# A change to a kernel

A Trainium2 kernel in raw Bass for eight cores. Each change is traced through the code before it is run; then its result is given, and at the end why.

## The inputs

From the reference program:

~~~python
D_MODEL = 1024
BATCH = 4
SEQ = 8192
DEPTH = 1
N_META = 16
GLA_HEADS = 4
GLA_DK = D_MODEL // 2
GLA_DV = D_MODEL
GLA_DKH = GLA_DK // GLA_HEADS
GLA_DVH = GLA_DV // GLA_HEADS
GLA_RANK = 16
GATE_TAU = 16.0
CHUNK = 64
META_PAD = CHUNK - N_META
CONF_CH = D_MODEL
CONF_K = 31
D_FF = 2816
FFN_K = 3
IN_WIDTHS = (GLA_DK, GLA_DK, GLA_DV, GLA_DV, GLA_RANK, 2 * CONF_CH, D_MODEL, D_MODEL)
N_IN = sum(IN_WIDTHS)
RMS_EPS = 1e-6
LN_EPS = 1e-5
def setup_inputs(seed: int = 0) -> dict:
    key = jax.random.key(seed)
    ks = jax.random.split(key, 24)
    nrm = lambda k, shape, s: jax.random.normal(k, shape, jnp.float32) * s
    return {
        "x": nrm(ks[0], (BATCH, SEQ, D_MODEL), 1.0),
        "meta_tokens": nrm(ks[1], (N_META, D_MODEL), 1.0),
        "norm_mix_g": 1.0 + nrm(ks[2], (DEPTH, D_MODEL), 0.02),
        "w_in": nrm(ks[3], (DEPTH, D_MODEL, N_IN), D_MODEL ** -0.5),
        "w_alpha_up": nrm(ks[4], (DEPTH, GLA_RANK, GLA_DK), GLA_RANK ** -0.5),
        "b_alpha": nrm(ks[5], (DEPTH, GLA_DK), 0.1),
        "gla_norm_g": 1.0 + nrm(ks[6], (DEPTH, GLA_DV), 0.02),
        "w_gla_o": nrm(ks[7], (DEPTH, GLA_DV, D_MODEL), GLA_DV ** -0.5),
        "conf_dw_w": nrm(ks[8], (DEPTH, CONF_K, CONF_CH), CONF_K ** -0.5),
        "conf_dw_b": nrm(ks[9], (DEPTH, CONF_CH), 0.02),
        "conf_ln_g": 1.0 + nrm(ks[10], (DEPTH, CONF_CH), 0.02),
        "conf_ln_b": nrm(ks[11], (DEPTH, CONF_CH), 0.02),
        "w_conf_o": nrm(ks[12], (DEPTH, CONF_CH, D_MODEL), CONF_CH ** -0.5),
        "w_out": nrm(ks[13], (DEPTH, D_MODEL, D_MODEL), D_MODEL ** -0.5),
        "norm_ffn_g": 1.0 + nrm(ks[14], (DEPTH, D_MODEL), 0.02),
        "w_up": nrm(ks[15], (DEPTH, D_MODEL, 2 * D_FF), D_MODEL ** -0.5),
        "ffn_dw_w": nrm(ks[16], (DEPTH, FFN_K, D_FF), FFN_K ** -0.5),
        "ffn_dw_b": nrm(ks[17], (DEPTH, D_FF), 0.02),
        "w_down": nrm(ks[18], (DEPTH, D_FF, D_MODEL), D_FF ** -0.5),
        "final_norm_g": 1.0 + nrm(ks[19], (D_MODEL,), 0.02),
    }
~~~

## The kernel

This version passes the check below. Parts that the changes do not touch are left out, as marked.

~~~python
import numpy as np
from contextlib import ExitStack
import concourse.bass as bass
import concourse.mybir as mybir
from concourse.bass_utils import run_bass_kernel_spmd
F32 = mybir.dt.float32
BF16 = mybir.dt.bfloat16
AF = mybir.ActivationFunctionType
ALU = mybir.AluOpType
D = 1024
NB = 3
TTM = NB * 128
DFF = 2816
NFC = DFF // 128
CK = 31
HALO = CK - 1
N_IN = 7184
RMS_EPS = 1e-6
LN_EPS = 1e-5
NSLOT = 5
NPE_TAPS = 29
NPSUM = 8
R_FG, R_G1, R_GG, R_CB, R_LG, R_LB, R_G2, R_CW, R_BA, R_FF = 0, 1, 2, 3, 4, 5, 6, 7, 38, 39
NROW = 64
class Bank:
    def __init__(self, b, n):
        self.b = b
        self.n = n
class Banks:
    def __init__(self):
        self.nxt = 0
        self.held = set()
        self.count = [0] * NPSUM
        self.at = {}
    def take(self, *name, hold=False):
        while self.nxt in self.held:
            self.nxt = (self.nxt + 1) % NPSUM
        b = self.nxt
        self.nxt = (b + 1) % NPSUM
        if hold:
            self.held.add(b)
        u = Bank(b, self.count[b])
        self.count[b] += 1
        self.at[name] = u
        return u
    def free(self, u):
        self.held.discard(u.b)
def build_program(npre_blocks, nfull_blocks):
    nc = bass.Bass("TRN2", target_bir_lowering=False)
    dt = lambda name, shape, dtype, kind: nc.dram_tensor(name, shape, dtype, kind=kind).ap()
# ... lines 51 to 71 left out
    def ws_piece(W, c0, ncols=256):
        return (W[:, c0:c0 + ncols].rearrange("(k p) j -> p k j", p=128), 8, ncols)
    def as_piece(W, k0, nk, c0):
        return (W[k0 * 128:(k0 + nk) * 128, c0:c0 + 512].rearrange("(k p) j -> p k j", p=128), nk, 512)
    def add(name, spec):
        pid[name] = len(pieces)
        pieces.append(spec)
# ... lines 79 to 109 left out
    NP = len(pieces)
    wsc = nc.dram_tensor("wsc", [NP, 128, 2048], BF16, kind="Internal").ap()
# ... lines 112 to 117 left out
    NPRE = len(pre_nb)
    assert nfull_blocks % NB == 0
    NFULL = nfull_blocks // NB
    nbs = pre_nb + [NB] * NFULL
    blk0 = [sum(nbs[:g]) for g in range(len(nbs) + 1)]
    order = [pid[n] for _ in range(NPRE) for n in pre_names] + [pid[n] for _ in range(NFULL) for n in full_names]
    with ExitStack() as stack:
        sb = lambda name, shape, dtype: stack.enter_context(nc.sbuf_tensor(name, shape, dtype))
        sem = lambda name: stack.enter_context(nc.semaphore(name))
        hb = [sb(f"hb{i}", [128, NB, D], F32) for i in range(2)]
        xn = sb("xn", [128, NB, D], BF16)
        Fm = [sb(f"Fm{i}", [128, 8, TTM], BF16) for i in range(2)]
# ... lines 130 to 155 left out
        identb = sb("identb", [128, 128], BF16)
# ... lines 157 to 162 left out
        st_ss = sb("st_ss", [128, 16], F32)
# ... lines 164 to 166 left out
        psb = [stack.enter_context(nc.psum_tensor(f"ps{i}", [128, 512], F32)) for i in range(NPSUM)]
        filled = [sem(f"filled{i}") for i in range(NPSUM)]
        drained = [sem(f"drained{i}") for i in range(NPSUM)]
# ... lines 170 to 183 left out
        ss_done = sem("ss_done")
        ln_done = sem("ln_done")
        rstd_done = sem("rstd_done")
        xn_pre = sem("xn_pre")
        xn_done = sem("xn_done")
# ... lines 189 to 213 left out
        P = Banks()
        U = P.at
        piece_free = []
        def actT(m):
            if m < 8:
                return sg1[:, m, :]
            if m < 16:
                return sg2[:, m - 8, :]
            if m < 20:
                return qt[:, m - 16, :]
            return kt[:, m - 20, :]
        def y32(c):
            return ebt[:, c, :] if c < 4 else enbt[:, c - 4, :]
        def cv(c, r_):
            return colv[:, c, r_:r_ + 1]
        def ffv(m, v_):
            s_, c = divmod(m, 8)
            return cv(c, R_FF + v_ * 3 + s_)
# ... lines 232 to 237 left out
        for v_ in range(4):
# ... lines 239 to 242 left out
        CST = 16 * (3 + len(vrows))
        def full(*name):
            u = U[name]
            return filled[u.b], u.n + 1
        def empty(*name):
            u = U[name]
            return drained[u.b], u.n + 1
        def S_new(blk, h):
            return (S_done, 2 * blk + h // 2 + 1) if h % 2 == 0 else empty('dS', blk, h // 2)
        def tensor_program(pe):
            seq = {'i': 0}
            def piece(name):
                i = seq['i']
                assert order[i] == pid[name], (name, i)
                seq['i'] = i + 1
                _, k, j = pieces[pid[name]]
                pe.wait_ge(piece_in[i % NSLOT], 16 * (i // NSLOT + 1))
                return wsl[i % NSLOT][:, 0:k * j].rearrange("p (k j) -> p k j", k=k)
            def take(*name, hold=False):
                u = P.take(*name, hold=hold)
                if u.n:
                    pe.wait_ge(drained[u.b], u.n)
                return u
            def wait_drained(*name):
                u = U[name]
                pe.wait_ge(drained[u.b], u.n + 1)
            def ws_matmul(u, wp, jc, src, TT):
                for k in range(8):
                    ins = pe.matmul(psb[u.b][:, 0:TT], wp[:, k, jc * 128:(jc + 1) * 128], src[:, k, 0:TT],
                                    start=(k == 0), stop=(k == 7))
                ins.then_inc(filled[u.b], 1)
            def ws_piece_done(u):
                piece_free.append((filled[u.b], u.n + 1))
            halves = {'n': 0}
            def as_group(tag, g, names, srcf, nb, nks):
                us = [take(*tag, b, hold=True) for b in range(nb)]
                kbase = 0
                for pi, nm in enumerate(names):
                    wp = piece(nm)
                    nk = nks[pi]
                    last = pi == len(names) - 1
                    for b in range(nb):
                        for kk in range(nk):
                            kc = kbase + kk
                            src = srcf(kc, b)
                            ins = pe.matmul(psb[us[b].b][:, 0:512], src[:, b * 128:(b + 1) * 128], wp[:, kk, :],
                                            start=(kc == 0), stop=(last and kk == nk - 1))
                        if last:
                            ins.then_inc(filled[us[b].b], 1)
                    if last:
                        piece_free.append((filled[us[-1].b], us[-1].n + 1))
                    else:
                        ins.then_inc(half_read, 1)
                        halves['n'] += 1
                        piece_free.append((half_read, halves['n']))
                    kbase += nk
                for u in us:
                    P.free(u)
            def transposes(tag, g, nb, ready):
                for b in range(nb):
                    u = take(tag, g, b)
                    s_, v_ = ready(b)
                    pe.wait_ge(s_, v_)
                    pst = psb[u.b][:, :].bitcast(BF16)
                    for c in range(8):
                        ins = pe.transpose(pst[:, c * 128:(c + 1) * 128], xn[:, b, c * 128:(c + 1) * 128], identb[:, :])
                    ins.then_inc(filled[u.b], 1)
            def alpha_and_k(g, TT, nb):
                wp = piece('alr')
                u = take('alr', g)
                for b in range(nb):
                    wait_drained('tru', g, b)
                for k in range(8):
                    ins = pe.matmul(psb[u.b][0:16, 0:TT], wp[:, k, 0:16], Fm[0][:, k, 0:TT],
                                    start=(k == 0), stop=(k == 7))
                ins.then_inc(filled[u.b], 1)
                ws_piece_done(u)
                if g == 0:
                    pe.wait_ge(wau_in, 16)
                wait_drained('alr', g)
                for h in range(4):
                    u = take('z', g, h)
                    pe.matmul(psb[u.b][:, 0:TT], wau[:, h * 128:(h + 1) * 128], alr_sb[:, 0:TT],
                              start=True, stop=True).then_inc(filled[u.b], 1)
                for i in range(2):
                    wp = piece(('k', i))
                    for jc in range(2):
                        u = take('k', g, 2 * i + jc)
                        ws_matmul(u, wp, jc, Fm[0], TT)
                    ws_piece_done(u)
            def v_proj(g, nb):
                for gg in range(2):
                    as_group(('v', g, gg), gg, [('v', gg, 0), ('v', gg, 1)], lambda kc, b: Fm[0][:, kc, :], nb, [4, 4])
            def kT_block(g, b):
                blk = blk0[g] + b
                u = take('kT', blk)
                pst = psb[u.b][:, :].bitcast(BF16)
                if b == 0:
                    for h in range(4):
                        wait_drained('k', g, h)
                for h in range(4):
                    ins = pe.transpose(pst[:, h * 128:(h + 1) * 128], kt[:, h, b * 128:(b + 1) * 128], identb[:, :])
                ins.then_inc(filled[u.b], 1)
            def state_block(g, b):
                blk = blk0[g] + b
                for hp in range(2):
                    u = take('dS', blk, hp)
                    if hp == 0:
                        wait_drained('kT', blk)
                        wait_drained('v', g, 0, b)
                        wait_drained('v', g, 1, b)
                    for hh in range(2):
                        h = 2 * hp + hh
                        ins = pe.matmul(psb[u.b][:, hh * 256:(hh + 1) * 256], kTs[:, b % 2, h * 128:(h + 1) * 128],
                                        vt[:, b, h * 256:(h + 1) * 256], start=True, stop=True)
                    ins.then_inc(filled[u.b], 1)
            pe.wait_ge(cst_in, CST)
            for c in range(8):
                u = take('vec', c)
                pe.transpose(psb[u.b][:, 0:NROW], vecs[0:NROW, 0, c * 128:(c + 1) * 128],
                             identf[0:NROW, 0:NROW]).then_inc(filled[u.b], 1)
            pe.wait_ge(identb_done, 1)
            for g in range(NPRE):
                nb = nbs[g]
                transposes('tru', g, nb, lambda b: (xn_pre, blk0[g] + b + 1))
                alpha_and_k(g, nb * 128, nb)
                v_proj(g, nb)
                for b in range(nb):
                    kT_block(g, b)
                    state_block(g, b)
            def head_transposes(ti):
                transposes('tru', NPRE + ti, NB, lambda b: (xn_done, 2 * NB * ti + b + 1))
            for ti in range(NFULL):
                g = NPRE + ti
                TT = TTM
                if ti == 0:
                    head_transposes(0)
                alpha_and_k(g, TT, NB)
# ... lines 381 to 403 left out
                def gla_scores(b):
                    sl = slice(b * 128, (b + 1) * 128)
                    u = take('sc', g, b)
                    if b == 0:
                        for h in range(4):
                            wait_drained('k', g, h)
                            wait_drained('q', g, h)
                    for h in range(4):
                        ins = pe.matmul(psb[u.b][:, h * 128:(h + 1) * 128], kt[:, h, sl], qt[:, h, sl],
                                        start=True, stop=True)
                    ins.then_inc(filled[u.b], 1)
                def gla_out(b):
                    sl = slice(b * 128, (b + 1) * 128)
                    blk = blk0[g] + b
                    us = [take('o', blk, 0, hold=True), take('o', blk, 1, hold=True)]
                    if blk:
                        pe.wait_ge(Sbf_done, 4 * blk)
                    wait_drained('sc', g, b)
                    wait_drained('v', g, 0, b)
                    wait_drained('v', g, 1, b)
                    for h in range(4):
                        u = us[h // 2]
                        oc = slice((h % 2) * 256, (h % 2 + 1) * 256)
                        pe.matmul(psb[u.b][:, oc], qt[:, h, sl], Sbf[:, h, :], start=True, stop=False)
                        ins = pe.matmul(psb[u.b][:, oc], sTs[:, b % 2, h * 128:(h + 1) * 128],
                                        vt[:, b, h * 256:(h + 1) * 256], start=False, stop=True)
                        if h % 2 == 1:
                            ins.then_inc(filled[u.b], 1)
                    state_block(g, b)
                    P.free(us[0])
                    P.free(us[1])
                gla_scores(0)
                kT_block(g, 0)
                for b in range(NB):
                    if b + 1 < NB:
                        gla_scores(b + 1)
                        kT_block(g, b + 1)
                    gla_out(b)
                transposes('trog', g, NB, lambda b: (drained[U['o', blk0[g] + b, 1].b], U['o', blk0[g] + b, 1].n + 1))
                um = take('mean', g, hold=True)
                uq = take('msq', g, hold=True)
                def stats_mm(c):
                    wait_drained('cv', g, c)
                    ins = pe.matmul(psb[um.b][:, 0:TT], onesb[:, :], ybf[:, c % 2, 0:TT], start=(c == 0), stop=(c == 7))
                    if c == 7:
                        ins.then_inc(filled[um.b], 1)
                    ins = pe.matmul(psb[uq.b][:, 0:TT], onesb[:, :], ysq[:, c % 2, 0:TT], start=(c == 0), stop=(c == 7))
                    if c == 7:
                        ins.then_inc(filled[uq.b], 1)
                    else:
                        ins.then_inc(stats_read, 1)
                if ti == 0:
                    pe.wait_ge(diag_done, 8 * NPE_TAPS)
                else:
                    pe.wait_ge(halo_done, ti)
                for c in range(8):
                    u = take('cv', g, c)
# ... lines 461 to 469 left out
                P.free(uq)
                for i in range(4):
                    wp = piece(('go', i))
                    for jc in range(2):
                        u = take('go', g, 2 * i + jc)
                        if i == 0 and jc == 0:
                            for b in range(NB):
                                wait_drained('trog', g, b)
                        ws_matmul(u, wp, jc, Fm[1], TT)
                    ws_piece_done(u)
                for i in range(4):
                    wp = piece(('co', i))
                    for jc in range(2):
                        u = take('co', g, 2 * i + jc)
                        if i == 0 and jc == 0:
                            pe.wait_ge(sc_done, 8 * ti + 8)
                        ws_matmul(u, wp, jc, Fm[0], TT)
                    ws_piece_done(u)
                def mg_src(kc, b):
                    if b == 0:
                        pe.wait_ge(mg_done, 8 * ti + kc + 1)
                    return Fm[1][:, kc, :]
                for gg in range(2):
                    as_group(('wo', g, gg), gg, [('wo', gg, 0), ('wo', gg, 1)], mg_src, NB, [4, 4])
                transposes('tru2', g, NB, lambda b: (xn_done, 2 * NB * ti + NB + b + 1))
                for i in range(11):
                    wp = piece(('ua', i))
                    if i == 0:
                        for b in range(NB):
                            wait_drained('tru2', g, b)
                    uas = []
                    for jc in range(2):
                        u = take('ua', g, 2 * i + jc, hold=True)
                        uas.append(u)
                        ws_matmul(u, wp, jc, Fm[0], TT)
                    ws_piece_done(u)
# ... lines 506 to 513 left out
                def act_src(kc, b):
                    if b == 0:
                        wait_drained('ub', g, kc)
                    return actT(kc)
# ... lines 518 to 520 left out
        def scalar_program(act):
            n = {'ss': 0, 'ln': 0, 'rstd': 0}
            def rstd_chain(ncols, dim, eps):
                act.activation(out=st_l[:, 0:ncols], in_=st_ss[:, 0:ncols], func=AF.Ln, scale=1.0 / dim,
                               bias=eps)._wait_ge(ss_done, n['ss']).then_inc(ln_done, 1)
                n['ln'] += 1
                act.activation(out=st_r[:, 0:ncols], in_=st_l[:, 0:ncols], func=AF.Exp,
                               scale=-0.5)._wait_ge(ln_done, n['ln']).then_inc(rstd_done, 1)
                n['rstd'] += 1
            def squares(hbuf, junk_of, nb, ready):
                for b in range(nb):
                    act.activation(out=junk_of(b), in_=hbuf[:, b, :], func=AF.Square,
                                   accum_out=st_ss[:, b:b + 1])._wait_ge(*ready(b)).then_inc(ss_done, 1)
                    n['ss'] += 1
            def scale_rows(hbuf, nb):
                for b in range(nb):
                    act.activation(out=xn[:, b, :], in_=hbuf[:, b, :], func=AF.Copy, scale=st_r[:, b:b + 1])._wait_ge(
                        rstd_done, n['rstd']).then_inc(xn_done, 1)
            def evict_transposes(tag, g, nb, grow, dst):
                for b in range(nb):
                    u = U[tag, g, b]
                    pst = psb[u.b][:, :].bitcast(BF16)
                    for c in range(8):
                        ins = act.activation(out=dst[:, c, b * 128:(b + 1) * 128], in_=pst[:, c * 128:(c + 1) * 128],
                                             func=AF.Copy, scale=cv(c, grow))
                        if c == 0:
                            ins._wait_ge(*full(tag, g, b))
                    ins.then_inc(drained[u.b], 1)
            def alpha(g, TT, nb, every):
                u = U['alr', g]
                act.activation(out=alr_sb[:, 0:TT], in_=psb[u.b][0:16, 0:TT],
                               func=AF.Copy)._wait_ge(*full('alr', g)).then_inc(drained[u.b], 1)
                if g == 0:
                    act.wait_ge(negb_done, 1)
                for h in range(4):
                    u = U['z', g, h]
                    if 4 * g + h >= 3:
                        act.wait_ge(scan_done, 4 * g + h - 2)
                    act.activation(out=a_e[:, h % 3, 0:TT], in_=psb[u.b][:, 0:TT], func=AF.Exp, scale=-1.0,
                                   bias=negb[:, h:h + 1])._wait_ge(*full('z', g, h)).then_inc(drained[u.b], 1)
                    act.activation(out=a_e[:, h % 3, 0:TT], in_=a_e[:, h % 3, 0:TT], func=AF.Ln,
                                   bias=1.0)._wait_ge(*empty('z', g, h)).then_inc(sp_ln, 1)
                    if every:
                        act.activation(out=ebt[:, h, 0:TT], in_=a_B[:, h % 2, 0:TT], func=AF.Exp,
                                       scale=-1.0 / 16)._wait_ge(scan_done, 4 * g + h + 1).then_inc(eb_done, 1)
                    else:
                        for b in range(nb):
                            c_ = b * 128 + 127
                            ins = act.activation(out=ebt[:, h, c_:c_ + 1], in_=a_B[:, h % 2, c_:c_ + 1],
                                                 func=AF.Exp, scale=-1.0 / 16)
                            if b == 0:
                                ins._wait_ge(scan_done, 4 * g + h + 1)
                        ins.then_inc(eb_done, 1)
                    act.activation(out=enbt[:, h, 0:TT], in_=a_B[:, h % 2, 0:TT], func=AF.Exp,
                                   scale=1.0 / 16).then_inc(enb_done, 1)
            def kT_evict(g, b):
                blk = blk0[g] + b
                u = U['kT', blk]
                if blk >= 2:
                    act.wait_ge(*full('dS', blk - 2, 1))
                act.activation(out=kTs[:, b % 2, :], in_=psb[u.b][:, :].bitcast(BF16)[:, 0:512],
                               func=AF.Copy)._wait_ge(*full('kT', blk)).then_inc(drained[u.b], 1)
            act.wait_ge(cst_in, CST)
            act.activation(out=identb[:, :], in_=identf[:, :], func=AF.Copy).then_inc(identb_done, 1)
            act.wait_ge(negb_done, 1)
            for g in range(NPRE):
                nb = nbs[g]
                def ready(b):
                    if g:
                        act.wait_ge(*full('tru', g - 1, nbs[g - 1] - 1))
                    return x_in[g % 2], 16 * (g // 2 + 1)
                squares(hb[g % 2], lambda b: xn[:, b, :], nb, ready)
                if g:
                    act.wait_ge(xn_pre, blk0[g])
                rstd_chain(nb, D, RMS_EPS)
                evict_transposes('tru', g, nb, R_G1, Fm[0])
                alpha(g, nb * 128, nb, False)
                for b in range(nb):
                    kT_evict(g, b)
            def head_norm(ti):
                g = NPRE + ti
                H = hb[g % 2]
                def ready(b):
                    if b == 0 and ti == 0:
                        act.wait_ge(*full('tru', g - 1, nbs[g - 1] - 1))
                        act.wait_ge(xn_pre, blk0[NPRE])
                    elif b == 0:
                        act.wait_ge(*full('tru2', g - 1, NB - 1))
                    return x_in[g % 2], 16 * (g // 2 + 1)
                squares(H, lambda b: xn[:, b, :], NB, ready)
                rstd_chain(NB, D, RMS_EPS)
                scale_rows(H, NB)
            for ti in range(NFULL):
                g = NPRE + ti
                TT = TTM
                H = hb[g % 2]
# ... lines 617 to 620 left out
                for gg in range(2):
                    for b in range(NB):
                        u = U['v', g, gg, b]
                        act.activation(out=vt[:, b, gg * 512:(gg + 1) * 512], in_=psb[u.b][:, 0:512],
                                       func=AF.Copy)._wait_ge(*full('v', g, gg, b)).then_inc(drained[u.b], 1)
                for gg in range(2):
                    for b in range(NB):
                        u = U['r', g, gg, b]
                        act.activation(out=rs[:, b, gg * 512:(gg + 1) * 512], in_=psb[u.b][:, 0:512],
                                       func=AF.Silu)._wait_ge(*full('r', g, gg, b)).then_inc(drained[u.b], 1)
                for c in range(8):
                    u = U['c2', g, c]
                    if c >= 2:
                        act.wait_ge(*empty('c1', g, c - 2))
                    act.activation(out=a_B[:, c % 2, 0:TT], in_=psb[u.b][:, 0:TT],
                                   func=AF.Sigmoid)._wait_ge(*full('c2', g, c)).then_inc(drained[u.b], 1)
                for nm, sg in (('gg', sg1), ('gc', sg2)):
                    for c in range(8):
                        u = U[nm, g, c]
                        act.activation(out=sg[:, c, 0:TT], in_=psb[u.b][:, 0:TT],
                                       func=AF.Sigmoid)._wait_ge(*full(nm, g, c)).then_inc(drained[u.b], 1)
                kT_evict(g, 0)
                for b in range(NB):
# ... lines 644 to 646 left out
                    for h in range(4):
                        if h % 2 == 0:
                            act.wait_ge(*full('o', blk, h // 2))
                        act.activation(out=Sbf[:, h, :], in_=S32[:, h, :],
                                       func=AF.Copy)._wait_ge(*S_new(blk, h)).then_inc(Sbf_done, 1)
                    for h in range(4):
                        u = U['o', blk, h // 2]
                        ins = act.activation(out=junk[:, :], in_=psb[u.b][:, (h % 2) * 256:(h % 2 + 1) * 256],
                                             func=AF.Square, accum_out=st_ss[:, h:h + 1])
                        ins._wait_ge(ss_done, n['ss']).then_inc(ss_done, 1)
                        n['ss'] += 1
                    if b:
# ... lines 659 to 661 left out
                for c in range(8):
# ... lines 663 to 668 left out
                    act.activation(out=ysq[:, c % 2, 0:TT], in_=psb[u.b][:, 0:TT], func=AF.Square,
                                   bias=cv(c, R_CB)).then_inc(drained[u.b], 1)
                um = U['mean', g]
                act.activation(out=a_e[:, 0, 0:TT], in_=psb[um.b][:, 0:TT],
                               func=AF.Copy)._wait_ge(*full('mean', g)).then_inc(mu_done, 1)
                act.activation(out=a_e[:, 2, 0:TT], in_=a_e[:, 1, 0:TT], func=AF.Ln,
                               bias=LN_EPS)._wait_ge(var_done, ti + 1).then_inc(lnv_done, 1)
                act.activation(out=psb[um.b][:, 0:TT], in_=a_e[:, 2, 0:TT], func=AF.Exp,
                               scale=-0.5)._wait_ge(lnv_done, ti + 1).then_inc(lrstd_done, 1)
                for c in range(8):
                    z_ = (z_done, 7 * ti + c + 1) if c < 7 else empty('msq', g)
                    act.activation(out=Fm[0][:, c, 0:TT], in_=mtmp[:, c % 2, 0:TT], func=AF.Silu, scale=cv(c, R_LG),
                                   bias=cv(c, R_LB))._wait_ge(*z_).then_inc(sc_done, 1)
                def ready2(b):
                    return empty('wo', g, 1, b)
# ... lines 684 to 689 left out
                for m in range(NFC):
                    if m >= 2:
                        act.wait_ge(*empty('ub', g, m - 2))
                    act.activation(out=a_B[:, m % 2, 0:TT], in_=a_e[:, m % 3, 0:TT],
                                   func=AF.Silu)._wait_ge(ff_done, 5 * (NFC * ti + m + 1)).then_inc(silu_done, 1)
                if ti + 1 < NFULL:
                    evict_transposes('tru', g + 1, NB, R_G1, Fm[0])
                squares(H, lambda b: rs[:, b, :], NB, lambda b: empty('dn', g, 1, b))
                rstd_chain(NB, D, RMS_EPS)
        def vector_program(dve):
# ... lines 700 to 713 left out
            for c in range(8):
                u = U['vec', c]
                dve.tensor_copy(colv[:, c, :], psb[u.b][:, 0:NROW])._wait_ge(*full('vec', c)).then_inc(drained[u.b], 1)
                dve.wait_ge(drained[u.b], u.n + 1)
            dve.tensor_scalar(negb[:, :], colv[:, 0:4, R_BA], -1.0, None, ALU.mult).then_inc(negb_done, 1)
            dve.wait_ge(zeros_done, 1)
            def scans(g, TT):
                for h in range(4):
                    if 4 * g + h >= 2:
                        dve.wait_ge(enb_done, 4 * g + h - 1)
                    dve.tensor_tensor_scan(a_B[:, h % 2, 0:TT], rmask[:, 0:TT], a_e[:, h % 3, 0:TT], 0.0,
                                           ALU.mult, ALU.add)._wait_ge(sp_ln, 4 * g + h + 1).then_inc(scan_done, 1)
            def k_evict(g, TT):
                for h in range(4):
                    u = U['k', g, h]
                    dve.wait_ge(enb_done, 4 * g + h + 1)
                    dve.tensor_tensor(kt[:, h, 0:TT], psb[u.b][:, 0:TT], enbt[:, h, 0:TT],
                                      ALU.mult)._wait_ge(*full('k', g, h)).then_inc(drained[u.b], 1)
            def state_block(g, b, pre):
                blk = blk0[g] + b
                for hp in range(2):
                    u = U['dS', blk, hp]
                    dve.wait_ge(*full('dS', blk, hp))
                    for hh in range(2):
                        h = 2 * hp + hh
                        el = ebt[:, h, b * 128 + 127:b * 128 + 128]
                        ins = dve.scalar_tensor_tensor(S32[:, h, :], psb[u.b][:, hh * 256:(hh + 1) * 256], el,
                                                       Sdec[:, h % 2, :], ALU.mult, ALU.add)
                        ins._wait_ge(Sdec_done, 4 * blk + h + 1)
                        if hh == 0:
                            ins.then_inc(S_done, 1)
                        else:
                            ins.then_inc(drained[u.b], 1)
                        if pre:
                            dve.tensor_copy(Sbf[:, h, :], S32[:, h, :])._wait_ge(*S_new(blk, h)).then_inc(Sbf_done, 1)
            for g in range(NPRE):
                nb = nbs[g]
                TT = nb * 128
                dve.wait_ge(rstd_done, g + 1)
                for b in range(nb):
                    dve.tensor_scalar(xn[:, b, :], hb[g % 2][:, b, :], st_r[:, b:b + 1], None,
                                      ALU.mult).then_inc(xn_pre, 1)
                scans(g, TT)
                k_evict(g, TT)
                for gg in range(2):
                    for b in range(nb):
                        u = U['v', g, gg, b]
                        dve.tensor_copy(vt[:, b, gg * 512:(gg + 1) * 512],
                                        psb[u.b][:, 0:512])._wait_ge(*full('v', g, gg, b)).then_inc(drained[u.b], 1)
                for b in range(nb):
                    state_block(g, b, True)
            for ti in range(NFULL):
                g = NPRE + ti
                TT = TTM
                H = hb[g % 2]
                base = NPRE + 1 + ti * 6
                scans(g, TT)
                k_evict(g, TT)
                for h in range(4):
                    u = U['q', g, h]
                    dve.wait_ge(eb_done, 4 * g + h + 1)
                    dve.scalar_tensor_tensor(qt[:, h, 0:TT], psb[u.b][:, 0:TT], 128.0 ** -0.5, ebt[:, h, 0:TT],
                                             ALU.mult, ALU.mult)._wait_ge(*full('q', g, h)).then_inc(drained[u.b], 1)
                if ti:
                    dve.wait_ge(halo_done, ti)
                for c in range(8):
                    u = U['c1', g, c]
                    dve.wait_ge(*empty('c2', g, c))
                    dve.tensor_tensor(cbuf[:, c, HALO:HALO + TT], psb[u.b][:, 0:TT], a_B[:, c % 2, 0:TT],
                                      ALU.mult)._wait_ge(*full('c1', g, c)).then_inc(drained[u.b], 1)
                def masked(b):
                    u = U['sc', g, b]
                    if b >= 2:
                        dve.wait_ge(*full('o', blk0[g] + b - 2, 1))
                    dve.tensor_tensor(sTs[:, b % 2, :], psb[u.b][:, 0:512], mask4[:, :],
                                      ALU.mult)._wait_ge(*full('sc', g, b)).then_inc(drained[u.b], 1)
                masked(0)
                for b in range(NB):
# ... lines 792 to 799 left out
                                                       psb[u.b][:, (h % 2) * 256:(h % 2 + 1) * 256], st_r[:, h:h + 1],
                                                       rs[:, b, h * 256:(h + 1) * 256], ALU.mult, ALU.mult)
                        if h == 0:
                            ins._wait_ge(rstd_done, base + b + 1)
                        if h % 2 == 1:
                            ins.then_inc(drained[u.b], 1)
                for c in range(8):
                    u = U['cv', g, c]
                    for j in range(NPE_TAPS, CK):
                        prev = (tap_done, (CK - NPE_TAPS) * (8 * ti + c) + j - NPE_TAPS) if j > NPE_TAPS else full('cv', g, c)
                        dve.scalar_tensor_tensor(psb[u.b][:, 0:TT], cbuf[:, c, j:j + TT], cv(c, R_CW + j),
                                                 psb[u.b][:, 0:TT], ALU.mult, ALU.add)._wait_ge(*prev).then_inc(tap_done, 1)
                um = U['mean', g]
                uq = U['msq', g]
                dve.tensor_tensor(a_e[:, 1, 0:TT], psb[um.b][:, 0:TT], a_e[:, 0, 0:TT],
                                  ALU.mult)._wait_ge(mu_done, ti + 1).then_inc(nmr_done, 1)
                dve.wait_ge(*full('msq', g))
                dve.tensor_tensor(a_e[:, 1, 0:TT], psb[uq.b][:, 0:TT], a_e[:, 1, 0:TT],
                                  ALU.subtract)._wait_ge(nmr_done, 2 * ti + 1).then_inc(var_done, 1)
                dve.scalar_tensor_tensor(psb[uq.b][:, 0:TT], a_e[:, 0, 0:TT], -1.0, psb[um.b][:, 0:TT],
                                         ALU.mult, ALU.mult)._wait_ge(lrstd_done, ti + 1).then_inc(nmr_done, 1)
                dve.wait_ge(nmr_done, 2 * ti + 2)
                for c in range(8):
# ... lines 823 to 829 left out
                for m in range(8):
                    u = U['go', g, m]
                    dve.tensor_tensor(sg1[:, m, 0:TT], psb[u.b][:, 0:TT], sg1[:, m, 0:TT],
                                      ALU.mult)._wait_ge(*full('go', g, m)).then_inc(drained[u.b], 1)
                for m in range(8):
                    u = U['co', g, m]
# ... lines 836 to 839 left out
                    dve.tensor_tensor(mtmp[:, m % 2, 0:TT], psb[u.b][:, 0:TT], sg2[:, m, 0:TT],
                                      ALU.mult)._wait_ge(*full('co', g, m)).then_inc(drained[u.b], 1)
                for gg in range(2):
                    for b in range(NB):
                        u = U['wo', g, gg, b]
                        dve.tensor_tensor(H[:, b, gg * 512:(gg + 1) * 512], psb[u.b][:, 0:512],
                                          H[:, b, gg * 512:(gg + 1) * 512],
                                          ALU.add)._wait_ge(*full('wo', g, gg, b)).then_inc(drained[u.b], 1)
                ff = 5 * NFC * ti
                for m in range(NFC):
                    ua = U['ua', g, m]
                    ub = U['ub', g, m]
                    A_ = a_e[:, m % 3, :]
                    pa = psb[ua.b]
                    if NFC * ti + m >= 3:
# ... lines 855 to 865 left out
                                             ALU.add)._wait_ge(ff_done, f0 + 4).then_inc(ff_done, 1)
                    dve.tensor_copy(fhalo[:, m, :], pa[:, TT - 2:TT])._wait_ge(
                        ff_done, f0 + 5).then_inc(drained[ua.b], 1)
                    dve.wait_ge(*full('ub', g, m))
                    dve.tensor_tensor(actT(m)[:, 0:TT], psb[ub.b][:, 0:TT], a_B[:, m % 2, 0:TT],
                                      ALU.mult)._wait_ge(silu_done, NFC * ti + m + 1).then_inc(drained[ub.b], 1)
                for gg in range(2):
                    for b in range(NB):
                        u = U['dn', g, gg, b]
                        dve.tensor_tensor(H[:, b, gg * 512:(gg + 1) * 512], psb[u.b][:, 0:512],
                                          H[:, b, gg * 512:(gg + 1) * 512],
                                          ALU.add)._wait_ge(*full('dn', g, gg, b)).then_inc(drained[u.b], 1)
                last = ti + 1 == NFULL
                for b in range(NB):
                    dve.scalar_tensor_tensor(H[:, b, :], H[:, b, :], st_r[:, b:b + 1], fgb[:, :], ALU.mult,
                                             ALU.mult)._wait_ge(rstd_done, base + (5 if last else 6)).then_inc(y_ready, 1)
        def gpsimd_program(pool):
            pool.dma_start(out=wau[:, :], in_=w_au[:, :]).then_inc(wau_in, 16)
            def cast(gi):
                for p_i, (src, k, j) in enumerate(pieces):
                    if cast_group[p_i] == gi:
                        pool.dma_start(out=wsc[p_i][:, 0:k * j].rearrange("p (k j) -> p k j", k=k),
                                       in_=src).then_inc(cast_done[gi], 16)
            taps = [(c, j) for c in range(8) for j in range(NPE_TAPS)]
            def diags(lo, hi):
                for c, j in taps[lo:hi]:
                    pool.tensor_scalar(diagR[:, c * NPE_TAPS + j, :], identb[:, :], cv(c, R_CW + j), 0.0, ALU.mult,
                                       ALU.add).then_inc(diag_done, 1)
            def decays(g, b):
                blk = blk0[g] + b
                for h in range(4):
                    el = ebt[:, h, b * 128 + 127:b * 128 + 128]
                    if b == 0:
                        pool.wait_ge(eb_done, 4 * g + h + 1)
                    if blk:
                        pool.wait_ge(*S_new(blk - 1, h))
                    ins = pool.tensor_scalar(Sdec[:, h % 2, :], S32[:, h, :], el, 0.0, ALU.mult, ALU.add)
                    if 4 * blk + h >= 2:
                        ins._wait_ge(*S_new(blk if h >= 2 else blk - 1, (h - 2) % 4))
                    ins.then_inc(Sdec_done, 1)
# ... lines 906 to 918 left out
            for ti in range(NFULL):
                g = NPRE + ti
                TT = TTM
# ... lines 922 to 936 left out
            def stream(upto):
                while st['i'] < min(upto, len(order)):
                    i = st['i']
                    p = order[i]
                    n_ = pieces[p][1] * pieces[p][2]
                    if i < NPRE * 7 or i < NPRE * 7 + NP:
                        sp.wait_ge(cast_done[cast_group[p]], cast_total[cast_group[p]])
                    if i >= NSLOT:
                        s_, v_ = piece_free[i - NSLOT]
                        sp.wait_ge(s_, v_)
                    sp.dma_start(out=wsl[i % NSLOT][:, 0:n_], in_=wsc[p][:, 0:n_]).then_inc(piece_in[i % NSLOT], 16)
                    st['i'] = i + 1
# ... lines 949 to 982 left out
            def _(e):
                tensor_program(e)
            @block.scalar
            def _(e):
                scalar_program(e)
            @block.vector
            def _(e):
                vector_program(e)
            @block.gpsimd
            def _(e):
                gpsimd_program(e)
            @block.sync
            def _(e):
                sync_program(e)
    return nc
NPRE_BLOCKS = 32
NFULL_BLOCKS = 33
_CACHE = {}
def make_core_inputs(inputs, npre, nfull, cores=None):
    x = np.asarray(inputs["x"], dtype=np.float32)
    B, S, _ = x.shape
# ... lines 1004 to 1029 left out
def kernel(**inputs):
    x = np.asarray(inputs["x"])
    B, S, _ = x.shape
# ... lines 1033 to 1046 left out
~~~

## The check

Each version is built for the chip and then run in the instruction-level simulator with its race detector on. The run must end, and the outputs must be finite and agree with the reference within bounds. A version can fail by a data race, a semaphore race, a deadlock, NaN or inf, wrong values, a read of memory that it has not written, or a refusal by the build. The simulator fills memory that was never written with NaN and refuses most reads of bytes that still belong to an earlier tile.

## Change 1, to the kernel above

~~~diff
--- before.py
+++ after.py
@@ -299,19 +299,20 @@
                 for u in us:
                     P.free(u)
             def transposes(tag, g, nb, ready):
-                for b in range(nb):
-                    u = take(tag, g, b)
-                    s_, v_ = ready(b)
-                    pe.wait_ge(s_, v_)
+                pe.wait_ge(*ready)
+                for cp in range(4):
+                    u = take(tag, g, cp)
                     pst = psb[u.b][:, :].bitcast(BF16)
-                    for c in range(8):
-                        ins = pe.transpose(pst[:, c * 128:(c + 1) * 128], xn[:, b, c * 128:(c + 1) * 128], identb[:, :])
+                    for c in (2 * cp, 2 * cp + 1):
+                        for b in range(nb):
+                            o_ = (c % 2) * TTM + b * 128
+                            ins = pe.transpose(pst[:, o_:o_ + 128], xn[:, b, c * 128:(c + 1) * 128], identb[:, :])
                     ins.then_inc(filled[u.b], 1)
             def alpha_and_k(g, TT, nb):
                 wp = piece('alr')
                 u = take('alr', g)
-                for b in range(nb):
-                    wait_drained('tru', g, b)
+                for cp in range(4):
+                    wait_drained('tru', g, cp)
                 for k in range(8):
                     ins = pe.matmul(psb[u.b][0:16, 0:TT], wp[:, k, 0:16], Fm[0][:, k, 0:TT],
                                     start=(k == 0), stop=(k == 7))
@@ -364,14 +365,14 @@
             pe.wait_ge(identb_done, 1)
             for g in range(NPRE):
                 nb = nbs[g]
-                transposes('tru', g, nb, lambda b: (xn_pre, blk0[g] + b + 1))
+                transposes('tru', g, nb, (xn_pre, blk0[g] + nb))
                 alpha_and_k(g, nb * 128, nb)
                 v_proj(g, nb)
                 for b in range(nb):
                     kT_block(g, b)
                     state_block(g, b)
             def head_transposes(ti):
-                transposes('tru', NPRE + ti, NB, lambda b: (xn_done, 2 * NB * ti + b + 1))
+                transposes('tru', NPRE + ti, NB, (xn_done, 2 * NB * ti + NB))
             for ti in range(NFULL):
                 g = NPRE + ti
                 TT = TTM
@@ -439,7 +440,8 @@
                         gla_scores(b + 1)
                         kT_block(g, b + 1)
                     gla_out(b)
-                transposes('trog', g, NB, lambda b: (drained[U['o', blk0[g] + b, 1].b], U['o', blk0[g] + b, 1].n + 1))
+                u = U['o', blk0[g] + NB - 1, 1]
+                transposes('trog', g, NB, (drained[u.b], u.n + 1))
                 um = take('mean', g, hold=True)
                 uq = take('msq', g, hold=True)
                 def stats_mm(c):
@@ -473,8 +475,8 @@
                     for jc in range(2):
                         u = take('go', g, 2 * i + jc)
                         if i == 0 and jc == 0:
-                            for b in range(NB):
-                                wait_drained('trog', g, b)
+                            for cp in range(4):
+                                wait_drained('trog', g, cp)
                         ws_matmul(u, wp, jc, Fm[1], TT)
                     ws_piece_done(u)
                 for i in range(4):
@@ -491,12 +493,12 @@
                     return Fm[1][:, kc, :]
                 for gg in range(2):
                     as_group(('wo', g, gg), gg, [('wo', gg, 0), ('wo', gg, 1)], mg_src, NB, [4, 4])
-                transposes('tru2', g, NB, lambda b: (xn_done, 2 * NB * ti + NB + b + 1))
+                transposes('tru2', g, NB, (xn_done, 2 * NB * ti + 2 * NB))
                 for i in range(11):
                     wp = piece(('ua', i))
                     if i == 0:
-                        for b in range(NB):
-                            wait_drained('tru2', g, b)
+                        for cp in range(4):
+                            wait_drained('tru2', g, cp)
                     uas = []
                     for jc in range(2):
                         u = take('ua', g, 2 * i + jc, hold=True)
@@ -537,15 +539,14 @@
                     act.activation(out=xn[:, b, :], in_=hbuf[:, b, :], func=AF.Copy, scale=st_r[:, b:b + 1])._wait_ge(
                         rstd_done, n['rstd']).then_inc(xn_done, 1)
             def evict_transposes(tag, g, nb, grow, dst):
-                for b in range(nb):
-                    u = U[tag, g, b]
+                n_ = nb * 128
+                for cp in (0, 2):
+                    u = U[tag, g, cp]
                     pst = psb[u.b][:, :].bitcast(BF16)
-                    for c in range(8):
-                        ins = act.activation(out=dst[:, c, b * 128:(b + 1) * 128], in_=pst[:, c * 128:(c + 1) * 128],
-                                             func=AF.Copy, scale=cv(c, grow))
-                        if c == 0:
-                            ins._wait_ge(*full(tag, g, b))
-                    ins.then_inc(drained[u.b], 1)
+                    act.activation(out=dst[:, 2 * cp, 0:n_], in_=pst[:, 0:n_], func=AF.Copy,
+                                   scale=cv(2 * cp, grow))._wait_ge(*full(tag, g, cp))
+                    act.activation(out=dst[:, 2 * cp + 1, 0:n_], in_=pst[:, TTM:TTM + n_], func=AF.Copy,
+                                   scale=cv(2 * cp + 1, grow)).then_inc(drained[u.b], 1)
             def alpha(g, TT, nb, every):
                 u = U['alr', g]
                 act.activation(out=alr_sb[:, 0:TT], in_=psb[u.b][0:16, 0:TT],
@@ -587,7 +588,7 @@
                 nb = nbs[g]
                 def ready(b):
                     if g:
-                        act.wait_ge(*full('tru', g - 1, nbs[g - 1] - 1))
+                        act.wait_ge(*full('tru', g - 1, 3))
                     return x_in[g % 2], 16 * (g // 2 + 1)
                 squares(hb[g % 2], lambda b: xn[:, b, :], nb, ready)
                 if g:
@@ -602,10 +603,10 @@
                 H = hb[g % 2]
                 def ready(b):
                     if b == 0 and ti == 0:
-                        act.wait_ge(*full('tru', g - 1, nbs[g - 1] - 1))
+                        act.wait_ge(*full('tru', g - 1, 3))
                         act.wait_ge(xn_pre, blk0[NPRE])
                     elif b == 0:
-                        act.wait_ge(*full('tru2', g - 1, NB - 1))
+                        act.wait_ge(*full('tru2', g - 1, 3))
                     return x_in[g % 2], 16 * (g // 2 + 1)
                 squares(H, lambda b: xn[:, b, :], NB, ready)
                 rstd_chain(NB, D, RMS_EPS)
@@ -717,6 +718,15 @@
                 dve.wait_ge(drained[u.b], u.n + 1)
             dve.tensor_scalar(negb[:, :], colv[:, 0:4, R_BA], -1.0, None, ALU.mult).then_inc(negb_done, 1)
             dve.wait_ge(zeros_done, 1)
+            def evict_transposes(tag, g, nb, grow, dst):
+                n_ = nb * 128
+                for cp in (1, 3):
+                    u = U[tag, g, cp]
+                    pst = psb[u.b][:, :].bitcast(BF16)
+                    dve.tensor_scalar(dst[:, 2 * cp, 0:n_], pst[:, 0:n_], cv(2 * cp, grow), None,
+                                      ALU.mult)._wait_ge(*full(tag, g, cp))
+                    dve.tensor_scalar(dst[:, 2 * cp + 1, 0:n_], pst[:, TTM:TTM + n_], cv(2 * cp + 1, grow), None,
+                                      ALU.mult).then_inc(drained[u.b], 1)
             def scans(g, TT):
                 for h in range(4):
                     if 4 * g + h >= 2:
@@ -753,6 +763,7 @@
                 for b in range(nb):
                     dve.tensor_scalar(xn[:, b, :], hb[g % 2][:, b, :], st_r[:, b:b + 1], None,
                                       ALU.mult).then_inc(xn_pre, 1)
+                evict_transposes('tru', g, nb, R_G1, Fm[0])
                 scans(g, TT)
                 k_evict(g, TT)
                 for gg in range(2):
@@ -767,6 +778,8 @@
                 TT = TTM
                 H = hb[g % 2]
                 base = NPRE + 1 + ti * 6
+                if ti == 0:
+                    evict_transposes('tru', g, NB, R_G1, Fm[0])
                 scans(g, TT)
                 k_evict(g, TT)
                 for h in range(4):
@@ -803,6 +816,7 @@
                             ins._wait_ge(rstd_done, base + b + 1)
                         if h % 2 == 1:
                             ins.then_inc(drained[u.b], 1)
+                evict_transposes('trog', g, NB, R_GG, Fm[1])
                 for c in range(8):
                     u = U['cv', g, c]
                     for j in range(NPE_TAPS, CK):
@@ -845,6 +859,7 @@
                         dve.tensor_tensor(H[:, b, gg * 512:(gg + 1) * 512], psb[u.b][:, 0:512],
                                           H[:, b, gg * 512:(gg + 1) * 512],
                                           ALU.add)._wait_ge(*full('wo', g, gg, b)).then_inc(drained[u.b], 1)
+                evict_transposes('tru2', g, NB, R_G2, Fm[0])
                 ff = 5 * NFC * ti
                 for m in range(NFC):
                     ua = U['ua', g, m]
@@ -869,6 +884,8 @@
                     dve.wait_ge(*full('ub', g, m))
                     dve.tensor_tensor(actT(m)[:, 0:TT], psb[ub.b][:, 0:TT], a_B[:, m % 2, 0:TT],
                                       ALU.mult)._wait_ge(silu_done, NFC * ti + m + 1).then_inc(drained[ub.b], 1)
+                if ti + 1 < NFULL:
+                    evict_transposes('tru', g + 1, NB, R_G1, Fm[0])
                 for gg in range(2):
                     for b in range(NB):
                         u = U['dn', g, gg, b]
~~~

### Trace

1. Inventory, in diff order.
 - `transposes`: one `pe.wait_ge(*ready)`, then four banks, each holding two columns c for all nb blocks at `o_ = (c % 2) * TTM + b * 128`. `filled` is incremented once per bank.
 - `alpha_and_k`, `go`, `ua`: the waits run over cp 0..3 instead of b.
 - Callers pass tuples: `xn_pre` at blk0+nb, `xn_done` at 2·NB·ti+NB and at 2·NB·ti+2·NB, and the drain of the last `o` bank for `trog`.
 - ACT `evict_transposes`: cp 0 and 2 only, two activations each. The `full('tru'/'tru2', …)` waits before xn reuse take index 3.
 - DVE gains its own `evict_transposes` for cp 1 and 3, called in five places: pre loop, ti == 0, trog, tru2, and next-tile tru.

2. Bank size and shapes. The bitcast bank is 2048 bytes, or 1024 bf16 columns. The largest index is 384+256+128 = 768, so it fits. With nb = 3, c even fills 0:384 and c odd fills 384:768; eviction reads `pst[:, 0:n_]` and `pst[:, TTM:TTM + n_]` with n_ = 384. With nb = 2 the writes are 0:256 and 384:640, and the reads are the same ranges. No unwritten column is read. Each 128-column run is even and starts at a multiple of 256 bytes. That is the case in which, by the Trainium skill's PSUM page, a 2-byte transpose puts every element at its own address and overwrites rather than accumulates.

3. Mapping. Bank cp holds c = 2cp and 2cp+1. ACT writes dst columns 0,1,4,5; DVE writes 2,3,6,7. Block b of c lands at `b*128` inside that column's row, where the old code put it. The scales `cv(2 * cp, grow)` and `cv(2 * cp + 1, grow)` match. The union is all eight columns.

4. Legality of the new DVE op. It is `tensor_scalar` with one PSUM bf16 input, a [128,1] SBUF scalar, and SBUF output. VectorE may read PSUM at any dtype aligned to its element; 768 bytes is aligned. There is one tensor input, so neither the second-PSUM-input trap nor the hang between two quadrant-mismatched SBUF inputs applies. `colv` is written earlier by DVE, with `dve.wait_ge(drained[u.b], u.n + 1)` after each column.

5. Counts. Each of the four banks gets one `filled` from PE and one `drained` from the second evicting instruction. Could that increment run ahead of the first evicting instruction? ACT and DVE queues are strict FIFO by the skill, and both reads sit on one engine. The next increment of the same `drained[b]` follows a later `take`, which waits `drained[u.b]` at u.n, so different engines' increments to it are ordered.

6. Does waiting only on the last event cover xn? Pre: the value blk0[g]+nb is reached after all nb `xn_pre` increments. Main: two `scale_rows` per tile give 3 increments each. For ti = 0, tru waits 3 and tru2 waits 6; for ti = 1 they are 9 and 12. trog waits the drain of `('o', blk0[g]+2, 1)`, the last xn-writing DVE instruction of the loop over b; earlier xn writes precede it on the DVE queue.

7. Overwriting xn. ACT no longer waits for cp 3 inside its eviction. Is xn reused too early? In the pre loop `ready` waits `full('tru', g - 1, 3)`, PE's last transpose group. In `head_norm` the waits are `full('tru', g - 1, 3)` and `full('tru2', g - 1, 3)`. For tru2's own squares, `ready2` returns `empty('wo', g, 1, b)`, and the wo matmuls come after trog on PE, whose matmuls complete in program order. DVE's `o` writes follow full `o`, issued by PE after tru. Each reuse is still behind the last reader.

8. DVE as a new writer of Fm. Fm[0] before tru is read by v_proj of the previous group (pre) or by ub (main); before tru2 by co. The transposes sit later on PE, except that the next-tile `head_transposes` call is not printed. `full(tag, g, cp)` therefore implies those reads are finished. ACT's Silu writes to Fm[0] were waited on by PE through `sc_done` before co. Fm[1] before trog was read by wo, and PE waited `mg_done` there. Readers after eviction wait all four: `for cp in range(4): wait_drained(...)` in `alpha_and_k`, go and ua.

9. Deadlock, pre. For g = 0: DVE writes xn, then waits `full('tru', 0, 1)`. PE needs only xn_pre and free banks. Per group the takes are tru0–3, alr, z0–3, k0–3, v…. z3 reuses tru0's bank (ACT) and k0 reuses tru1's (DVE), both drained by evictions earlier in their engines' queues than the z or k work. A middle group takes banks last used by kT or dS of group g−1; DVE finished `state_block(g-1, …)` before reaching the next evict. The last, possibly shorter group has the same order.

10. Deadlock, trog. The eight preceding takes are o,o,dS,dS for b=1 and again for b=2. trog takes the four b=1 banks; mean and msq take the b=2 `o` banks. DVE drains `o` before its trog evict. The dS drain call for a full tile lies in the omitted lines inside the DVE loop over b; every later cv needs it too. cv rotates over six banks and reaches trog banks from c=2; DVE's evict precedes its tap loop, so no circle appears.

11. Deadlock, tru2. Prior users are co and wo. DVE has drained all of them before calling the tru2 evict, and PE then needs only `xn_done` from ACT, whose waits are wo drains. The ff loop comes after, when ua and ub exist.

12. Deadlock, next-tile tru. DVE now waits tru before evicting dn. Were PE to run dn first, tru2 and tru3 would take dn banks that DVE has not yet drained, a circle. The `head_transposes(ti + 1)` call is left out. Printed facts: `act_src` occupies 514–517 and only 518–520 follow. A dn loop with its `as_group` call needs at least two lines and a guarded call two more, four in ordinary layout, so three lines do not hold both. The call then fits in 506–513, ahead of dn. In that order tru takes the banks of i = 9, drained in the ff loop; dn takes those of i = 10 and then tru0, tru1, which ACT and DVE evict before touching dn. The last tile skips the evict on both printed engines.

13. Remaining omissions. ACT's eviction calls at ti == 0, trog and tru2, and parts of the pool and sync programs, are not printed; the diff leaves them unaltered and the argument list is unchanged. ('trog', g, b) names with b < 3 still exist, so no lookup fails.

14. Forecast. No printed line yields a fault. The riskiest point is the DVE wait for next-tile tru ahead of dn, closed as far as visible by the line room before `act_src`. The riskiest access is DVE writing Fm[0], closed by `_wait_ge(*full(tag, g, cp))`. A pass is expected.

Verdict before the run: it passes the check (chance of passing: 87 in 100).

### Result

The version failed with a data race.

~~~text
RaceCondition: Single-core race (core 0)
WRITE(xn) without proper synchronization with prior op READ(xn) which is PE instruction #2495, but this WRITE is only synchronized with PE instructions through #2494.
Prior Instruction I-3368 :  PE Matmult out=[dt.bfloat16@ps7_set:[[1024, 128], [1, 128]]] in=[dt.bfloat16@identb_set:[[128, 128], [1, 128]], dt.bfloat16@xn_set+768:[[3072, 128], [1, 128]]] start_tensor_calc=True stop_tensor_calc=True is_transpose=True tile_size=(128, 128) tile_position=(0, 0) 
Current Instruction I-23075 : ACT Activation wait:S[x_in0]>=112 out=[dt.bfloat16@xn_set:[[3072, 128], [1, 1024]], dt.float32@st_ss_set:[[16, 128], [1, 1]]] in=[dt.float32@hb0_set:[[3072, 128], [1, 1024]], 0, 1, 0] func=ActivationFunctionType.Square  update:S[ss_done]++1
~~~

## Trying a fix

The writer is the ACT Square for block 0 in `head_norm`: `S[x_in0]>=112` makes g = 12. The reader, PE #2495, transposes `xn` from element 768, so c = 6, b = 0, the first transpose of cp 3; #2494 ends cp 2. In `squares`, Python creates `act.activation(...)` before it evaluates `*ready(b)`. The waits that `ready` emits, `full('tru2', g - 1, 3)` included, therefore stand behind that Square. Formerly ACT's own eviction waited for the last transpose bank; the change's `for cp in (0, 2)` leaves it at cp 2. A repair must put the wait before the first write. Calling `ready(b)` first does this in one place for all callers, the pre loop and the `ti == 0` branch included, and keeps the split eviction.

~~~diff
--- before.py
+++ after.py
@@ -532,6 +532,7 @@
             def squares(hbuf, junk_of, nb, ready):
                 for b in range(nb):
+                    s_, v_ = ready(b)
                     act.activation(out=junk_of(b), in_=hbuf[:, b, :], func=AF.Square,
-                                   accum_out=st_ss[:, b:b + 1])._wait_ge(*ready(b)).then_inc(ss_done, 1)
+                                   accum_out=st_ss[:, b:b + 1])._wait_ge(s_, v_).then_inc(ss_done, 1)
                     n['ss'] += 1
             def scale_rows(hbuf, nb):
~~~

The cp 3 wait now precedes the block 0 Square, and PE's increment follows every transpose of `tru2`, so all reads of `xn` are ordered. No count changes. The moved waits need only PE transposes and DVE `xn_pre` work that do not depend on this Square, so a new deadlock is unlikely. The remaining risk is a second race or a circle in DVE's new evictions, especially next-tile `tru` before `dn`, whose PE order is not printed. Chance of passing: 88 in 100.

The patched version passed the check.

The run confirms that moving `ready(b)` ahead of the Square removes the race and leaves no failure in the check; the patched version was not run on a chip. The patch cures the fault and keeps the split eviction. It gives up only the unsafe overlap of the block 0 Square with the last transposes. A wait on bank 3 at the end of ACT's `evict_transposes` would also order the two; it was not run. The Square belongs to `head_norm`: only the pre loop and `head_norm` write `xn` with a Square that waits on `x_in`, and in the pre loop ACT has already waited `full('alr', g - 1)`, which PE signals after the last transposes. The place of ACT's next-tile `head_norm` call is not printed; that it follows tru2's eviction directly is inferred from the message, in which ACT is synchronised with PE just up to the end of cp 2.

## Why change 1 failed

The rule that decides the case is Python's evaluation order: a method's argument is evaluated after the call it is chained to, so a wait emitted inside that argument enters the queue behind the instruction. Before the change, ACT's waits on every transpose bank protected these lines. By the Trainium skill's architecture page, engines synchronise only through semaphores, so on a chip ACT could overwrite the block before PE reads it (not run).

The trace in hindsight. Step 7 went wrong. It said that in `head_norm` "the waits are `full('tru', g - 1, 3)` and `full('tru2', g - 1, 3)`" and that "Each reuse is still behind the last reader". It took the place of a wait in the source for its place in the queue and never expanded `act.activation(...)._wait_ge(*ready(b))` into emission order. The line is printed, so step 14's "No printed line yields a fault" was false as well.

Step 7 did ask about the wait removed from ACT's eviction, but closed it on this misplaced wait. In the pre loop the closure holds for another reason: `alpha` waits `full('alr', g)`, issued by PE after cp 3. Between tru2's eviction and the next Square no such wait is printed, and the message shows that none is there.

Step 12's argument from line room is a guess about omitted layout. The patched version's pass shows that the DVE wait makes no deadlock, but not that the layout is as guessed. The counts in steps 2, 6 and 10 stand.

To carry over. When a change splits an eviction between engines, list which `filled` waits each engine loses. Then check that any wait emitted inside a helper passed to `._wait_ge(*ready(b))` really precedes the instruction, since Python emits the instruction first.
